# A change to a kernel

A Trainium2 kernel in raw Bass. Each change is traced through the code before it is run; then its result is given, and at the end why.

## The inputs

From the reference program:

~~~python
D_MODEL = 1024
BATCH = 1
SEQ = 1024
DEPTH = 1
DEC_BATCH = 1
DEC_SEQ = 1024
PAST_LEN = 128
MIX_W = D_MODEL
POOL_W = MIX_W // 2
N_POOL = 4
POOL_GROUP = POOL_W // N_POOL
POOL_WINDOWS = (2, 4, 8, 16)
HEAD_DIM = 64
N_HEADS = (MIX_W - POOL_W) // HEAD_DIM
N_KV = 2
GROUP = N_HEADS // N_KV
Q_W = N_HEADS * HEAD_DIM
KV_W = N_KV * HEAD_DIM
IN_W = POOL_W + Q_W + 2 * KV_W
AX_DIM = HEAD_DIM // 2
ROPE_THETA = 10000.0
GRID_W = 64
Q_BLOCK = 128
D_FF = ((8 * D_MODEL // 3 + 255) // 256) * 256
PLE_DIM = 256
EPS = 1e-6
kernel_name = "hybrid_pool_gqa_axial_encoder"
_drawn_inputs = setup_inputs
def setup_inputs(seed: int = 0) -> dict:
    key = jax.random.key(seed)
    ks = jax.random.split(key, 24)
    f32 = jnp.float32
    def nrm(k, shape, scale):
        return jax.random.normal(k, shape, f32) * scale
    def gain(k, shape):
        return 1.0 + 0.05 * jax.random.normal(k, shape, f32)
    return {
        "x_prompt": nrm(ks[0], (BATCH, SEQ, D_MODEL), 1.0),
        "x_sample": nrm(ks[1], (DEC_BATCH, DEC_SEQ, D_MODEL), 1.0),
        "p_prompt": nrm(ks[2], (DEPTH, BATCH, SEQ, PLE_DIM), 1.0),
        "p_sample": nrm(ks[3], (DEPTH, DEC_BATCH, DEC_SEQ, PLE_DIM), 1.0),
        "ln_mix_pre": gain(ks[4], (DEPTH, D_MODEL)),
        "ln_mix_post": gain(ks[5], (DEPTH, D_MODEL)),
        "w_in": nrm(ks[6], (DEPTH, D_MODEL, IN_W), D_MODEL ** -0.5),
        "pool_w": nrm(ks[7], (DEPTH, N_POOL, POOL_GROUP, POOL_GROUP), POOL_GROUP ** -0.5),
        "pool_scale": gain(ks[8], (DEPTH, POOL_W)),
        "q_norm": gain(ks[9], (DEPTH, HEAD_DIM)),
        "k_norm": gain(ks[10], (DEPTH, HEAD_DIM)),
        "w_out": nrm(ks[11], (DEPTH, MIX_W, D_MODEL), MIX_W ** -0.5),
        "ln_ffn_pre": gain(ks[12], (DEPTH, D_MODEL)),
        "ln_ffn_post": gain(ks[13], (DEPTH, D_MODEL)),
        "w_gate": nrm(ks[14], (DEPTH, D_MODEL, D_FF), D_MODEL ** -0.5),
        "w_up": nrm(ks[15], (DEPTH, D_MODEL, D_FF), D_MODEL ** -0.5),
        "w_down": nrm(ks[16], (DEPTH, D_FF, D_MODEL), D_FF ** -0.5),
        "w_ple_proj": nrm(ks[17], (DEPTH, PLE_DIM, D_MODEL), PLE_DIM ** -0.5),
        "w_ple_gate": nrm(ks[18], (DEPTH, D_MODEL, D_MODEL), D_MODEL ** -0.5),
        "b_ple_gate": nrm(ks[19], (DEPTH, D_MODEL), 0.02),
    }
def setup_inputs(seed=0):
    import zlib
    import numpy as np
    out = dict(_drawn_inputs(seed))
    spreads = {}
    factors = {'q_norm': 8.0, 'k_norm': 8.0, 'b_ple_gate': 29.053}
    for name, (base, spread) in spreads.items():
        noise = np.random.default_rng([zlib.crc32(name.encode()), seed]).standard_normal(out[name].shape)
        drawn = base * np.exp(spread * noise) if base else spread * noise
        out[name] = __import__('jax').numpy.asarray(drawn.astype(out[name].dtype))
    for name, factor in factors.items():
        out[name] = (out[name] * factor).astype(out[name].dtype)
    return out
~~~

## The kernel

This version passes the check below. Parts that the changes do not touch are left out, as marked.

~~~python
import itertools
from collections import namedtuple
from contextlib import ExitStack, contextmanager
import numpy as np
import concourse.bass as bass
from concourse import mybir
F32 = mybir.dt.float32
F32R = mybir.dt.float32r
BF16 = mybir.dt.bfloat16
ALU = mybir.AluOpType
ACT = mybir.ActivationFunctionType
AX = mybir.AxisListType
P = 128
D = 1024
SEQ = 1024
NSEQ = 2
KT = D // P
NT = SEQ // P
# ... lines 19 to 28 left out
IN_W = POOL_W + Q_W + 2 * KV_W
GRID_W = 64
ROPE_THETA = 10000.0
DFF = 2816
PLE = 256
EPS = 1e-6
CH = 512
NCH = NSEQ * SEQ // CH
NP = 7
# ... lines 38 to 40 left out
FORM = (0, 2, 1, 4, 5, 3, 6)
NJ = DFF // P // 2
DPART = (3, 3, 3, 2)
DPART0 = (0, 3, 6, 9)
KG = KT // 2
Unit = namedtuple("Unit", "n seq down j part q nk fill")
def ffn_units():
    out = []
    for s in range(NSEQ):
        for j in range(NJ):
            out.append(Unit(len(out), s, False, j, 0, 0, KG, 5 * s))
        for part in range(len(DPART)):
            for q in range(2):
                out.append(Unit(len(out), s, True, 0, part, q, DPART[part], 5 * s + 1 + part))
    return out
UNITS = ffn_units()
NU = len(UNITS)
NST = NU * NP
LASTP = len(DPART) - 1
FIRST_OF = {u.fill: u.n for u in reversed(UNITS)}
NG = NJ
# ... lines 62 to 68 stand in the diff
    counts = [0]
    for u in UNITS:
        counts.append(counts[-1] + (3 if u.down and u.part else 0))
    return counts
POOL_ADDS = pool_add_counts()
def fill_pieces(f):
    nk = UNITS[FIRST_OF[f]].nk
# ... lines 76 to 82 stand in the diff
        POST_SQ = len(USES)
        USES += [("piece", 0)] * KT
        POST_X2 = len(USES)
        USES += [("row", n) for n in range(KT) for _ in range(2)]
# ... lines 87 to 93 stand in the diff
    def by(self, ins, n=1):
        ins.then_inc(self.sem, n)
        self.count += n
    @property
    def value(self):
# ... lines 99 to 110 left out
def misc_schedule():
# ... lines 112 to 121 left out
    return {k: n for n, k in enumerate(order)}
# ... lines 123 to 126 left out
POOL_STEPS = 2 * sum(n + 5 for n in range(NPOOL)) + 2 * (NH - 1) + 2 * (NT // 2)
AB_STEPS = 13
V_STEPS = 138
def encoder_layer(nc, x, p, ident_d, cos_d, sin_d, edge_d, g_mix_pre, g_mix_post, w_in, pool_w,
                  pool_scale, q_norm, k_norm, w_out, g_ffn_pre, g_ffn_post, w_gate, w_up, w_down,
# ... lines 132 to 138 stand in the diff
    with top:
        def sem(name):
            return top.enter_context(nc.semaphore(name))
        def sb(stack, name, shape, dt=F32):
            return stack.enter_context(nc.sbuf_tensor(name, shape, dt))
        ps = top.enter_context(nc.psum_tensor("ps", [P, 8, 512], F32))
# ... lines 145 to 154 left out
        waited = {e: sem(f"waited_{n}") for n, e in enumerate(
# ... lines 156 to 220 left out
        forms = sb(s_d, "forms", [P, 4, KG, P])
# ... lines 222 to 228 left out
        two = ExitStack()
        s_reg = ExitStack()
        reg = sb(s_reg, "reg", [P, KG, NP, 2, CH], F32R)
# ... lines 232 to 246 left out
        yrow = sb(s_ple, "yrow", [P, 2, NT, P])
        xr = sb(s_ple, "xr", [P, 2, SEQ])
        fb = sb(s_ple, "fb", [P, KT, SEQ])
        xb = sb(s_ple, "xb", [P, 2, SEQ])
        sqb = sb(s_ple, "sqb", [P, SEQ])
# ... lines 252 to 258 stand in the diff
        g11 = sb(two, "g11", [P, CH])
        stg = sb(two, "stg", [P, 3, 2 * CH])
        sumsq = sb(two, "sumsq", [P, SEQ])
        s_sum = ExitStack()
        sumhl = sb(s_sum, "sumhl", [P, 2, CH], F32R)
        s_sum.close()
        rnorm = sb(two, "rnorm", [P, SEQ])
        two.close()
        S = {n: sem(n) for n in (
# ... lines 268 to 274 left out
            "xd_in0", "xd_in1", "gains_in", "a_turned", "c_hi", "c_split", "mix_c0", "mix_done",
            "m_sum", "m_root", "mix_read", "x1_ready", "x1_sum", "x1_root", "h2_ready", "x1_turned", "x1_out",
            "h2_turned", "h2_out", "x1_stored", "h2_forms", "h2_st0", "h2_st1",
            "eps_set", "ones_set",
            "raw_w0", "raw_w1", "w_sums", "w_hi", "w_split", "step_done", "op_hi", "op_split",
# ... lines 280 to 305 stand in the diff
            if k < 2 or k >= KT:
                return raw[:, k % 2, 0:(IN_W if k < KT else D)], f"raw_in{k % 2}"
            if k < KT - 3:
                return early[:, k - 2, :], f"strip_in{k}"
            at = (k - KT + 3) * IN_W
            return heads[:].rearrange("p t h d -> p (t h d)")[:, at:at + IN_W], f"strip_in{k}"
# ... lines 312 to 317 left out
        def _(sp):
            def const(dst, src):
                sp.dma_start(dst, src).then_inc(consts_in, 16)
            def rows_in(n, slot):
                sp.dma_start(xs_a[:, slot, :], x[DS(n), :, :].rearrange("t p d -> p (t d)"))\
                    .then_inc(S[f"xa_in{slot}"], 16)
            def strip(k):
                src = w_in[k * P:(k + 1) * P, :] if k < KT else w_out[(k - KT) * P:(k - KT + 1) * P, :]
                dst, name = strip_place(k)
                sp.dma_start(dst, src).then_inc(S[name], 16)
# ... lines 328 to 344 left out
            with sp.Fori(0, NSEQ) as g:
# ... lines 346 to 369 left out
                def store(t, c, o):
                    n = g * NT + t
                    sp.wait_ge(S["x1_out"], n + 1)
                    sp.dma_start(x1t_d[DS(c), :, :, o:o + P].rearrange("c p k n -> p (c k) n"),
                                 x1t[:]).then_inc(S["x1_stored"], 16)
                def store_forms(t):
                    o, b = (t - NT // 2) * P, t % 2
                    sp.wait_ge(S["h2_forms"], g * (NT // 2) + t - NT // 2 + 1)
                    for m, rows in ((0, h2a[:, t - 4, 0:KG]), (5, h2a[:, t - 4, KG:KT]), (3, h2b[:, b, KG:KT]),
                                    (1, forms[:, 0]), (2, forms[:, 1]), (4, forms[:, 2]), (6, forms[:, 3])):
                        sp.dma_start(h2f_d[DS(g), :, m, :, o:o + P].rearrange("g p k n -> p (g k) n"),
                                     rows).then_inc(S[f"h2_st{b}"], 16)
                for t in range(NT):
# ... lines 383 to 386 left out
                    else:
                        rows_in((g * NT + NT + t % 2) % (NSEQ * NT), t % 2)
                    store(t, 2 * g + t // 4, (t % 4) * P)
                    if t > NT // 2:
                        store_forms(t - 1)
                store_forms(NT - 1)
                for k in range(KT - 3):
# ... lines 394 to 414 stand in the diff
                    if kind == "piece":
                        sp.wait_ge(S["stg_free"], PIECES[use - 2])
                    else:
                        sp.wait_ge(S["x2_out"], 16 * (n + 1))
                dst = stg[:, use % 3, 0:src.shape[1] * src.shape[2]]
                sp.dma_start(dst.rearrange("p (k n) -> p k n", n=src.shape[2]), src)\
# ... lines 421 to 446 stand in the diff
                             ev[:, tile]).then_inc(S[f"ev_out{tile}"], 16)
            def norm_in(u, i):
                if 1 <= u.j <= 3 and i in (0, 2, 4) and 3 * (u.j - 1) + i // 2 < KT:
                    n = 3 * (u.j - 1) + i // 2
                    if n == 0:
                        for k in range(3):
                            sp.wait_ge(S[f"ev_out{k}"], 16 * EV_OUT[k][FIRST_OF[5]])
                    stage_in(POST_SQ + n, f_d[0, :, n, :].rearrange("p (t n) -> p t n", t=2))
                if 6 <= u.j <= 9:
                    n = 2 * (u.j - 6) + (i >= 3)
                    if i in (0, 3):
                        stage_in(POST_X2 + 2 * n, f_d[0, :, n, :].rearrange("p (t n) -> p t n", t=2))
                        stage_in(POST_X2 + 2 * n + 1, x1t_d[0:2, :, n, :].rearrange("c p n -> p c n"))
                    if i in (2, 5):
                        sp.wait_ge(S["x2_sum"], n + 1)
                        sp.dma_start(x2_d[0, :, n, :], stg[:, (POST_X2 + 2 * n) % 3, :]).then_inc(S["x2_out"], 16)
            sp.wait_ge(S["x1_stored"], NSEQ * NT * 16)
# ... lines 464 to 473 stand in the diff
                for i in range(NP):
# ... lines 475 to 501 stand in the diff
                            fill_in(f, m)
            u = UNITS[-1]
            f_out(u, 0, "c_end", 0, 1)
            f_out(u, 2, "d_end", KG, 0)
            for k in range(3):
                sp.wait_ge(S[f"ev_out{k}"], 16 * EV_OUT[k][NU])
            sp.wait_ge(S["step_done"], NST)
# ... lines 509 to 565 left out
        def _(pool):
# ... lines 567 to 572 left out
            with repeat(pool, NSEQ, {step: POOL_STEPS}) as g:
                stages[pool] = (g, 0)
                stage_end(pool)
                def windows(job):
# ... lines 577 to 599 left out
                    at = 8 if hf == 0 else 512
# ... lines 601 to 609 left out
                    nc.gpsimd.tensor_tensor(mt_hl[:, 1, :], m[:, 8:520], mt_hl[:, 0, :].bitcast(F32),
                                            ALU.subtract).then_inc(S["m_ready"], 1)
                def add_parts(hc):
                    h, half = hc // 2, hc % 2
                    pool.wait_ge(S["misc_free"], g * NMISC + MISC[("o", hc)] + 1)
                    nc.gpsimd.tensor_tensor(heads[:, 4 * half:4 * half + 4, h, :], oparts[:, 0],
                                            oparts[:, 1], ALU.add).then_inc(S["o_added"], 1)
                def q_split(h, half):
# ... lines 618 to 620 left out
                    rows = heads[:, 4 * half:4 * half + 4, h, :]
                    go(nc.gpsimd.tensor_copy(qh[:, half, :, 0, :].bitcast(F32R), rows))
                    nc.gpsimd.tensor_tensor(qh[:, half, :, 1, :], rows, qh[:, half, :, 0, :],
                                            ALU.subtract).then_inc(S["qh_ready"], 1)
# ... lines 625 to 641 left out
                pool.dma_start(gpost[:], g_mix_post.partition_broadcast(P)).then_inc(S["gains_in"], 16)
                pool.dma_start(gffn[:], g_ffn_pre.partition_broadcast(P)).then_inc(S["gains_in"], 16)
                for t in range(NT // 2, NT):
# ... lines 645 to 649 left out
                    alone(pool)
                    nc.gpsimd.tensor_tensor(forms[:, 2], hi[:, KG:KT], hi[:, 0:KG], ALU.subtract)
                    go(nc.gpsimd.tensor_tensor(forms[:, 0], hi[:, 0:KG], lo[:, 0:KG], ALU.subtract))
                    go(nc.gpsimd.tensor_tensor(forms[:, 1], hi[:, KG:KT], forms[:, 0], ALU.subtract))
                    nc.gpsimd.tensor_tensor(forms[:, 3], lo[:, KG:KT], forms[:, 1], ALU.subtract)\
# ... lines 655 to 675 stand in the diff
                ins.then_inc(S["w_sums"], 1)
            def forms_of(u, which):
                n = NG * u.seq + u.j
                if which == 0:
                    pool.wait_ge(S["ff_done"], 4 * n + 3)
                    ins = nc.gpsimd.tensor_tensor(ev[:, 1, 1], ev[:, 1, 0], ev[:, 2, 0], ALU.subtract)
                elif which == 1:
                    pool.wait_ge(S["t_done"], 4 * n + 1)
                    ins = nc.gpsimd.tensor_tensor(ev[:, 2, 0], ev[:, 2, 0], g11[:], ALU.subtract)
                elif which == 2:
                    pool.wait_ge(S["t_done"], 4 * n + 2)
                    ins = nc.gpsimd.tensor_tensor(ev[:, 2, 1], ev[:, 1, 0], ev[:, 2, 0], ALU.subtract)
                else:
                    pool.wait_ge(S["ff_done"], 4 * n + 4)
                    pool.wait_ge(S["t_done"], 4 * n + 3)
                    ins = nc.gpsimd.tensor_tensor(ev[:, 0, 1], ev[:, 0, 0], ev[:, 2, 1], ALU.subtract)
                ins.then_inc(S["t_done"], 1)
            def add_base(u, which):
                pool.wait_ge(S["b_sum"], u.n + 1)
                t = acc[:, acc_at(u, (0, 2, 3)[which])]
                nc.gpsimd.tensor_tensor(t, t, ev[:, 0], ALU.add).then_inc(S["acc_sum"], 1)
            for which in range(4):
                if which == 3:
                    pool.wait_ge(S["w_split"], 2)
                sums(UNITS[0], which)
            for u in UNITS:
                nxt = UNITS[u.n + 1] if u.n + 1 < NU else None
                for i in range(NP):
# ... lines 704 to 714 left out
                    if not u.down and u.seq == 1 and 6 <= u.j <= 9 and i in (2, 5):
# ... lines 716 to 719 left out
                        nc.gpsimd.tensor_tensor(t, t, r, ALU.add).then_inc(S["x2_sum"], 1)
            for n in range(KT):
                pool.wait_ge(S["x2_scaled"], KT + n + 1)
                pool.wait_ge(S[f"xb_in{n % 2}"], 16 * (n // 2 + 1))
                nc.gpsimd.tensor_tensor(fb[:, n], fb[:, n], xb[:, n % 2], ALU.add).then_inc(S["fx_done"], 1)
        @block.tensor
        def _(pe):
# ... lines 727 to 741 left out
            with pe.Fori(0, NSEQ) as g:
# ... lines 743 to 749 left out
                def first_columns():
                    for k in range(KT):
                        pe.wait_ge(S["strip_split"], g * 16 + k + 1)
                        for out, at, n in ((ps[:, 4, 0:2 * KV_W], POOL_W + Q_W, 2 * KV_W),
# ... lines 754 to 757 left out
                            if k == KT - 1:
                                last.then_inc(S["u_done" if at == 0 else "kv_done"], 1)
# ... lines 760 to 870 left out
                def turn_a(t):
                    n = g * NT + t
                    pe.wait_ge(S["c_split"], n)
                    rows = heads[:, t].rearrange("p h d -> p (h d)")
# ... lines 875 to 892 left out
                def turn_back(t, which):
# ... lines 894 to 900 left out
                    src = (x1, h2)[which]
                    for k in range(KT):
                        last = turn(ps[:, 5 + k // 4, (k % 4) * P:(k % 4 + 1) * P], src[:, k * P:(k + 1) * P])
                    last.then_inc(S[("x1_turned", "h2_turned")[which]], 1)
# ... lines 905 to 921 left out
                turn_x(NT)
                turn_back(NT - 1, 1)
                stage_end(pe)
            def product(u, i):
# ... lines 926 to 932 stand in the diff
                    for k in range(u.nk):
                        for n, (a, e) in enumerate(((0, 0), (0, 1), (1, 0))):
                            last = nc.tensor.matmul(
                                ps[:, 2 * chain + m, :], ring[:, st % 3, a, m, k * P:(k + 1) * P],
                                reg[:, k, i, e, :], start=OPENS[i] and k == 0 and n == 0,
                                stop=k == u.nk - 1 and n == 2, skip_group_check=not OPENS[i])
                last.then_inc(S["step_done"], 1)
            def token_sums(t, src, bank):
                for e in range(2):
                    last = mm(ps[:, bank, :], ones[:], src[:, e, :], e == 0, e == 1)
# ... lines 943 to 1004 left out
            for n, done in enumerate(("a_end", "b_sum", "c_end", "d_end")):
                pe.wait_ge(S[done], NU)
# ... lines 1007 to 1015 left out
        def _(act):
            copy = lambda out, src, **k: nc.scalar.activation(out, src, ACT.Copy, **k)
# ... lines 1018 to 1031 left out
            def turned_hi(n, s):
                act.wait_ge(S["x_turned"], n + 1)
                act.wait_ge(S["q_done"], n + 1)
                copy(ht[:, s, 0].rearrange("p k n -> p (k n)"), pair(0)).then_inc(S["ht_hi"], 1)
# ... lines 1036 to 1038 left out
            with act.Fori(0, NSEQ) as g:
                stages[act] = (g, 0)
                def strip(k):
                    src, landed = strip_place(k)
                    act.wait_ge(S[landed], strips_landed(g, k))
                    if k < KT:
                        ins = copy(win[:, 0, k, :], src, scale=gin[:, k:k + 1])
                    elif k < KT + 4:
                        ins = copy(wout_a[:, 0, k - KT, :], src)
                    else:
                        ins = copy(wout_b[:, 0, k - KT - 4, :], src)
# ... lines 1050 to 1099 left out
                def q_out(h, half):
# ... lines 1101 to 1103 left out
                    copy(qs[:, h % 2, half * 512:(half + 1) * 512], ps[:, 7, :]).then_inc(S["misc_free"], 1)
                def o_out(hc):
# ... lines 1106 to 1108 left out
                    copy(ot[:], ps[:, 6, :]).then_inc(S["o_out"], 1)
# ... lines 1110 to 1158 left out
                def x1_out(t):
                    n = g * NT + t
                    act.wait_ge(S["x1_turned"], n + 1)
                    act.wait_ge(S["x1_stored"], n * 16)
                    copy(x1t[:].rearrange("p k n -> p (k n)"), pair(5)).then_inc(S["x1_out"], 1)
                def h2_out(t):
# ... lines 1165 to 1170 left out
                    at = h2a[:, t] if t < NT // 2 else h2b[:, b]
                    copy(at.rearrange("p k n -> p (k n)"), pair(5)).then_inc(S["h2_out"], 1)
# ... lines 1173 to 1188 left out
                post_b(NT - 1)
                x1_out(NT - 1)
                turned_hi(g * NT + NT, 0)
                h2_out(NT - 1)
                stage_end(act)
# ... lines 1194 to 1202 stand in the diff
            def fill_hi(f, i):
                u = UNITS[FIRST_OF[f]]
                if f:
                    act.wait_ge(S["step_done"], NP * (u.n - 1) + i + 1)
                for n, (k, size) in enumerate(fill_pieces(f)):
                    use = FILL_USE[f] + i * len(fill_pieces(f)) + n
                    act.wait_ge(S[f"stg_in{use % 3}"], 16 * (use // 3 + 1))
                    if f == 5 and k == 2:
                        act.wait_ge(S[("d_sum", "a_end", "c_end", "d_end")[i % 4]], u.n - (1 if i < 4 else 0))
                    copy(reg[:, k:k + size, i, 0, :],
                         stg[:, use % 3, 0:size * CH].rearrange("p (k n) -> p k n", n=CH)).then_inc(S["op_hi"], 1)
            def silu(u, which):
                n = NG * u.seq + u.j
                if which == 0:
                    act.wait_ge(S["step_done"], NP * u.n + 5)
                    if n:
                        act.wait_ge(S["t_done"], 4 * n)
                        act.wait_ge(S["g11_out"], 16 * n)
                    out, src = g11[:], ps[:, 0, :]
                else:
# ... lines 1223 to 1232 stand in the diff
                if 1 <= u.j <= 3 and i in (1, 3, 5) and 3 * (u.j - 1) + i // 2 < KT:
                    use = POST_SQ + 3 * (u.j - 1) + i // 2
                    act.wait_ge(S[f"stg_in{use % 3}"], 16 * (use // 3 + 1))
                    nc.scalar.activation(stg[:, use % 3, :], stg[:, use % 3, :], ACT.Square).then_inc(S["f_sq"], 1)
                if u.j == 5 and i == 0:
# ... lines 1238 to 1240 left out
            for st in range(-4, NST + 1):
                u, i = UNITS[min(max(st, 0) // NP, NU - 1)], st % NP
                inside = 0 <= st < NST
                if inside and i == 2:
                    middle(u)
                if st + 2 < NST and st >= -1:
                    weights_hi(st + 2)
                if st and i == 0:
# ... lines 1249 to 1266 stand in the diff
                b = m % 2
                act.wait_ge(S[f"ple_in{b}"], 32 * (m // 2 + 1))
                if m >= 2:
                    act.wait_ge(S["proj_done"], m - 1)
                copy(gsp[:, b, 0], graw[:, b])
                copy(psp[:, b, 0], praw[:, b]).then_inc(S["g_hi"], 1)
# ... lines 1273 to 1279 left out
            def y_rows(m):
# ... lines 1281 to 1284 left out
                copy(yrow[:, b].rearrange("p t n -> p (t n)"), pair(6)).then_inc(S["y_out"], 1)
            tile_hi(0)
            for k in range(KT):
                use = PLE_USE + k
                act.wait_ge(S[f"stg_in{use % 3}"], 16 * (use // 3 + 1))
                copy(x2r[:, k, 0], stg[:, use % 3, :]).then_inc(S["x2_hi"], 1)
            for m in range(2 * KT):
# ... lines 1292 to 1294 left out
                if m == KT - 1:
                    for k in range(KT):
# ... lines 1297 to 1301 left out
                        copy(x2r[:, k, 0], fb[:, k]).then_inc(S["x2_hi"], 1)
# ... lines 1303 to 1322 left out
        def _(dve):
# ... lines 1324 to 1337 left out
            def head_sums(src, h, done):
                a = tmp_a[:, 0:h, :]
                go(V.tensor_tensor(a, src, src, ALU.mult))
                V.tensor_reduce(small[:, 6:6 + h], a, AX.X, ALU.add).then_inc(done, 1)
            def head_norm_rope(src, h, gain, t, out, rooted, n):
# ... lines 1343 to 1347 left out
                two = lambda ap: ap.rearrange("p h (d e) -> p h d e", e=2)
# ... lines 1349 to 1366 left out
            with repeat(dve, NSEQ, {step: V_STEPS}) as g:
# ... lines 1368 to 1431 left out
                for half in range(2):
                    rows = heads[:, 4 * half:4 * half + 4, 0, :]
# ... lines 1434 to 1438 left out
                for s in range(NSTEP):
# ... lines 1440 to 1442 left out
                    for half in range(2):
                        dve.wait_ge(S["p_hi"], 2 * (g * NSTEP + s) + half + 1)
                        at = (slice(None), (s // 4) % 2, slice(None), slice(4 * half, 4 * half + 4),
# ... lines 1446 to 1483 left out
                dve.wait_ge(S["gains_in"], 32 * (g + 1))
# ... lines 1485 to 1496 left out
            def weights_lo(st):
                u, i = UNITS[st // NP], st % NP
                dve.wait_ge(S["w_hi"], st + 1)
                V.tensor_tensor(ring_block(u, st, 1), weight_source(u, i), f(ring_block(u, st, 0)),
                                ALU.subtract).then_inc(S["w_split"], 1)
            def fill_lo(fill, i):
                pieces = fill_pieces(fill)
                for n, (k, size) in enumerate(pieces):
                    use = FILL_USE[fill] + i * len(pieces) + n
                    dve.wait_ge(S["op_hi"], FILL_PIECE[fill] + i * len(pieces) + n + 1)
# ... lines 1507 to 1510 left out
                dve.sem_inc(S["op_split"], 1)
            flat = lambda ap: ap.rearrange("p x n -> p (x n)")
            def g_tile(u):
                dve.wait_ge(S["a_mid"], u.n + 1)
                dve.wait_ge(S["step_done"], NP * u.n + 2)
                V.tensor_tensor(flat(ev[:, 0]), flat(ev[:, 0]), pair(2), ALU.add).then_inc(S["b_sum"], 1)
            def c22_middle(u):
                dve.wait_ge(S["step_done"], NP * u.n + 3)
# ... lines 1519 to 1527 left out
                if not u.down or u.part == LASTP:
                    dve.wait_ge(S["ev_out1"], 16 * EV_OUT[1][u.n])
                    dve.wait_ge(S["t_done"], 4 * NG * (u.seq + 1) if u.down else 4 * (NG * u.seq + u.j))
                V.tensor_tensor(flat(out), flat(base), pair(4), ALU.add).then_inc(S["c_mid"], 1)
            def c22_end(u):
                dve.wait_ge(S["step_done"], NP * u.n + 4)
                dve.wait_ge(S["c_mid"], u.n + 1)
                t = acc[:, acc_at(u, 0)] if u.down and u.part < LASTP else ev[:, 1]
                V.tensor_tensor(flat(t), flat(t), pair(6), ALU.add).then_inc(S["d_sum"], 1)
            def c11_end(u):
                dve.wait_ge(S["step_done"], NP * u.n + 5)
# ... lines 1539 to 1544 left out
                V.tensor_tensor(flat(out), flat(t), pair(0), ALU.add).then_inc(S["a_end"], 1)
            def c12_end(u):
                dve.wait_ge(S["step_done"], NP * u.n + 6)
# ... lines 1548 to 1558 left out
                V.tensor_tensor(flat(out), flat(base), pair(4), ALU.add).then_inc(S["c_end"], 1)
            def c21_end(u):
                dve.wait_ge(S["step_done"], NP * u.n + 7)
# ... lines 1562 to 1572 left out
                V.tensor_tensor(flat(out), flat(base), pair(6), ALU.add).then_inc(S["d_end"], 1)
            def gated(u, which):
                n = NG * u.seq + u.j
                dve.wait_ge(S["silu"], 4 * n + which + 1)
                if which == 0:
                    V.tensor_tensor(g11[:], g11[:], ps[:, 1, :], ALU.mult).then_inc(S["ff_done"], 1)
                    dve.wait_ge(S["ff_done"], 4 * n + 1)
                    dve.sem_inc(S["a_end"], 1)
# ... lines 1581 to 1586 stand in the diff
                    .then_inc(S["sum_split"], 1)
            def norm_step(u, i):
                if 1 <= u.j <= 4 and (u.j, i) != (1, 0) and i in (0, 2, 4):
                    n = 3 * (u.j - 1) + i // 2 - 1
                    if n < KT:
                        use = POST_SQ + n
                        dve.wait_ge(S["f_sq"], n + 1)
                        if n == 0:
                            go(V.tensor_copy(sumsq[:], stg[:, use % 3, :]))
# ... lines 1596 to 1606 left out
                if 6 <= u.j <= 9 and i in (1, 4):
                    n = 2 * (u.j - 6) + (i == 4)
                    use = POST_X2 + 2 * n
                    dve.wait_ge(S[f"stg_in{use % 3}"], 16 * (use // 3 + 1))
# ... lines 1611 to 1614 left out
            for st in range(-4, NST + 1):
                u, i = UNITS[min(max(st, 0) // NP, NU - 1)], st % NP
                inside = 0 <= st < NST
                before = UNITS[st // NP - 1] if st > 0 and i == 0 else None
# ... lines 1619 to 1622 left out
                if inside and i == 3:
                    c22_middle(u)
                if inside and i == 4:
                    c22_end(u)
                if inside and i == 5 and u.down and u.part:
                    c11_end(u)
                if inside and i == 6:
                    c12_end(u)
                if st + 2 < NST and st >= -1:
# ... lines 1632 to 1637 stand in the diff
                if inside and not u.down and i == 6:
# ... lines 1639 to 1646 stand in the diff
                b = m % 2
                dve.wait_ge(S["g_hi"], m + 1)
                V.tensor_tensor(gsp[:, b, 1], graw[:, b], f(gsp[:, b, 0]), ALU.subtract)
                V.tensor_tensor(psp[:, b, 1], praw[:, b], f(psp[:, b, 0]), ALU.subtract).then_inc(S["g_split"], 1)
            def tokens_lo(s):
                dve.wait_ge(S["pp_hi"], s + 1)
                for k in range(2):
                    last = V.tensor_tensor(pturn[:, k, 1], pair(2 + 2 * k), f(pturn[:, k, 0]), ALU.subtract)
                last.then_inc(S["pp_split"], 1)
            def y_sum(m):
# ... lines 1657 to 1666 left out
                V.tensor_tensor(t, t, xr[:, n % 2] if s == 0 else fb[:, n], ALU.add).then_inc(S["y_ready"], 1)
            tile_lo(0)
            for k in range(KT):
                use = PLE_USE + k
# ... lines 1671 to 1675 left out
            for m in range(2 * KT):
# ... lines 1677 to 1688 left out
                if m in (2, 3):
                    for k in range(4 * m - 8, 4 * m - 4):
                        dve.wait_ge(S["f_sq"], KT + k + 1)
                        if k == 0:
                            ins = V.tensor_copy(sumsq[:], sqb[:])
                        else:
                            dve.wait_ge(S["sq_done0"], k)
                            ins = V.tensor_tensor(sumsq[:], sumsq[:], sqb[:], ALU.add)
                        ins.then_inc(S["sq_done0"], 1)
                if m == 4:
                    dve.wait_ge(S["sq_done0"], KT)
                    go(V.tensor_copy(plehl[:, :, 0], sumsq[:].rearrange("p (t n) -> p t n", t=2)))
                    V.tensor_tensor(plehl[:, :, 1], sumsq[:].rearrange("p (t n) -> p t n", t=2),
                                    f(plehl[:, :, 0]), ALU.subtract).then_inc(S["sum_split"], 1)
# ... lines 1703 to 1727 left out
def kernel(x_prompt, x_sample, p_prompt, p_sample, ln_mix_pre, ln_mix_post, w_in, pool_w, pool_scale,
# ... lines 1729 to 1734 left out
    rows = lambda a, b, n: np.concatenate([np.asarray(a).reshape(NT, P, n), np.asarray(b).reshape(NT, P, n)])
# ... lines 1736 to 1750 left out
~~~

## The check

Each version is built for the chip and then run in the instruction-level simulator with its race detector on. The run must end, and the outputs must be finite and agree with the reference within bounds. A version can fail by a data race, a semaphore race, a deadlock, NaN or inf, wrong values, a read of memory that it has not written, or a refusal by the build. The simulator fills memory that was never written with NaN and refuses most reads of bytes that still belong to an earlier tile. The race detector takes semaphore waits and drains, with what follows from them, as order. Queue order serves between TensorE's matmuls and transposes, except in the row-tile case below; on another engine it does not order a compute instruction's write after an earlier compute instruction's read, whatever the distance. It also counts as data races, when nothing orders them, two engines on one PSUM bank and 32-partition quadrant, reads included; two matmuls from different row tiles of one tiling mode into one bank and quadrant; and two Pool instructions in which different Q7 cores both read or both write the same 16 partitions, the cores being counted from each operand's start partition. A wait on an engine's compute instruction covers its earlier compute instructions. Most reads of SBUF or PSUM bytes last written under another tensor's name are refused, padding included.

## Change 1, to the kernel above

~~~diff
--- before.py
+++ after.py
@@ -62,7 +62,7 @@
 def evict_counts(k):
     counts = [0]
     for u in UNITS:
-        counts.append(counts[-1] + (1 if not u.down else (1, 1, 2)[k] if u.part == LASTP else 0))
+        counts.append(counts[-1] + ((0, 1, 1)[k] if not u.down else (1, 1, 2)[k] if u.part == LASTP else 0))
     return counts
 EV_OUT = tuple(evict_counts(k) for k in range(3))
 def pool_add_counts():
@@ -76,7 +76,7 @@
     return [(k, min(2, nk - k)) for k in range(0, nk, 2)]
 FILL_USE = {}
 USES = []
-for _f in range(10):
+for _f in (0, 5):
     FILL_USE[_f] = len(USES)
     USES += [("piece", 0)] * (NP * len(fill_pieces(_f)))
     if _f == 5:
@@ -87,7 +87,10 @@
 PLE_USE = len(USES)
 USES += [("piece", 0)] * KT
 PIECES = tuple(itertools.accumulate([0] + [kind == "piece" for kind, _ in USES]))
-FILL_PIECE = tuple(itertools.accumulate([0] + [NP * len(fill_pieces(f)) for f in range(10)]))
+FILL_PIECE = {0: 0, 5: NP * len(fill_pieces(0))}
+HI_USES = 5
+def hi_landed(slot, uses):
+    return 16 * len(range(slot, uses, 3))
 class Signal:
     def __init__(self, sem, start=0):
         self.sem, self.base, self.count = sem, start, 0
@@ -132,7 +135,7 @@
                   w_proj, w_pgate, b_pgate, y):
     x1t_d = nc.dram_tensor("x1_turned", (NCH, P, KT, CH), F32, kind="Internal").ap()
     h2f_d = nc.dram_tensor("h2_forms", (NSEQ, P, NP, KG, CH), F32, kind="Internal").ap()
-    fff_d = nc.dram_tensor("ff_forms", (NSEQ, P, NP, NJ, CH), F32, kind="Internal").ap()
+    fff_d = nc.dram_tensor("ff_forms", (NSEQ, P, NP, NJ, 2, CH), F32R, kind="Internal").ap()
     f_d = nc.dram_tensor("f_turned", (NSEQ, P, KT, SEQ), F32, kind="Internal").ap()
     x2_d = nc.dram_tensor("x2_turned", (NSEQ, P, KT, SEQ), F32, kind="Internal").ap()
     top = ExitStack()
@@ -252,7 +255,8 @@
         plehl = sb(s_ple, "plehl", [P, 2, 2, CH], F32R)
         s_ple.close()
         sb(two, "reg_all", [P, KG * NP * 2 * CH + 2 * CH])
-        wraw = sb(two, "wraw", [P, 2, 8 * CH])
+        wraw = sb(two, "wraw", [P, 3, 4 * CH])
+        fhi = sb(two, "fhi", [P, 3, 2, CH], F32R)
         ws = sb(two, "ws", [P, 2, 2, CH])
         ring = sb(two, "ring", [P, 3, 2, 2, CH], F32R)
         ev = sb(two, "ev", [P, 3, 2, CH])
@@ -280,26 +284,38 @@
             "stg_in0", "stg_in1", "stg_in2", "stg_free",
             "a_mid", "b_sum", "c_mid", "d_sum", "a_end", "c_end", "d_end", "acc_sum",
             "silu", "ff_done", "t_done", "g11_out", "ev_out0", "ev_out1", "ev_out2",
+            "f_hi", "f_lo", "raw_w2",
             "f_sq", "sum_split", "sum_done", "sum_root", "inv_done", "x2_scaled", "x2_sum", "x2_out",
             "ple_in0", "ple_in1", "xr_in0", "xr_in1", "p_in", "pp_turned", "pp_hi", "pp_split",
             "g_hi", "g_split", "gate_done", "proj_done", "sig_done", "prod_done", "y_ready",
             "y_turned", "y_out", "y_st0", "y_st1", "x2_hi", "x2_split", "x2_free", "fb_in", "xb_in0", "xb_in1",
             "sq_done0", "fx_done",
             "pads_set")}
+        later = {**{f"op_in{i}": ("strip_in" + str(i + 2), 48 if i < 3 else 32) for i in range(6)},
+                 "op_in6": ("xd_in0", 16 * NT), "fhi_out0": ("xd_in1", 16 * NT),
+                 "fhi_out1": ("x1_stored", 16 * NSEQ * NT), "fhi_out2": ("gains_in", 32 * NSEQ)}
+        def on(name):
+            return S[later[name][0]]
+        def at_least(name, n):
+            return on(name), later[name][1] + n
         DS = lambda i, n=1: bass.ds(i, n)
-        gate_view = lambda b: wraw[:, b].rearrange("p (x h m k n) -> p x h m k n", x=2, h=2, m=2, k=KG)
-        down_view = lambda b: wraw[:, b].rearrange("p (h m k x n) -> p h m k x n", h=2, m=2, k=KG, x=2)
+        half_at = lambda u, m: (2 * u.n + m) % 3
+        gate_view = lambda u, m: wraw[:, half_at(u, m)].rearrange("p (h x k n) -> p h x k n", x=2, h=2, k=KG)
+        down_view = lambda u, m: wraw[:, half_at(u, m)].rearrange("p (h k x n) -> p h k x n", h=2, k=KG, x=2)
         def raw_block(u, nh, m):
             if u.down:
-                return down_view(u.n % 2)[:, nh, m, 0:u.nk].rearrange("p k x n -> p x k n")
-            return gate_view(u.n % 2)[:, :, nh, m]
+                return down_view(u, m)[:, nh, 0:u.nk].rearrange("p k x n -> p x k n")
+            return gate_view(u, m)[:, nh]
         def sum_block(u, which):
             return ws[:, which].rearrange("p x (k n) -> p x k n", n=P)[:, :, 0:u.nk]
         def ring_block(u, st, half):
             return ring[:, st % 3, half].rearrange("p x (k n) -> p x k n", n=P)[:, :, 0:u.nk]
         def weight_source(u, i):
-            return (raw_block(u, 0, 0), sum_block(u, 1), sum_block(u, 0), raw_block(u, 1, 0),
+            return (raw_block(u, 0, 0), sum_block(u, 1), raw_block(u, 1, 0), sum_block(u, 0),
                     raw_block(u, 0, 1), sum_block(u, 1), raw_block(u, 1, 1))[i]
+        def half_landed(u, m):
+            h = 2 * u.n + m
+            return S[f"raw_w{h % 3}"], sum(16 * (2 if UNITS[v // 2].down else 4) for v in range(h % 3, h + 1, 3))
         def acc_at(u, block):
             return 4 * u.q + block
         def strip_place(k):
@@ -394,21 +410,24 @@
                     sp.wait_ge(S[strip_place(k)[1]], (g + 1) * (5 if k < 2 else 1) * 16 + 16)
                     alone(sp)
                 stage_end(sp)
-            def weights_in(u):
-                b = u.n % 2
-                if u.n >= 2:
-                    sp.wait_ge(S["w_split"], NP * (u.n - 1))
+            def weights_in(u, m):
+                if u.n:
+                    before = 2 * u.n + m - 3
+                    if before >= 0:
+                        sp.wait_ge(S["w_split"], NP * (before // 2) + (NP if before % 2 else 3))
+                landed = S[f"raw_w{half_at(u, m)}"]
                 for nh in range(2):
-                    for m in range(2):
-                        if u.down:
-                            r0, c0 = (NJ * m + DPART0[u.part]) * P, (KG * nh + 2 * u.q) * P
-                            rows = w_down[r0:r0 + u.nk * P, c0:c0 + 2 * P].rearrange("(k p) n -> p k n", p=P)
-                            at = down_view(b)[:, nh, m, 0:u.nk].rearrange("p k x n -> p k (x n)")
-                        else:
-                            c0 = (u.j + NJ * nh) * P
-                            rows = (w_gate, w_up)[m][:, c0:c0 + P].rearrange("(k p) n -> p k n", p=P)
-                            at = gate_view(b)[:, m, nh].rearrange("p m k n -> p (m k) n")
-                        sp.dma_start(at, rows).then_inc(S[f"raw_w{b}"], 16)
+                    if u.down:
+                        r0, c0 = (NJ * m + DPART0[u.part]) * P, (KG * nh + 2 * u.q) * P
+                        sp.dma_start(down_view(u, m)[:, nh, 0:u.nk].rearrange("p k x n -> p k (x n)"),
+                                     w_down[r0:r0 + u.nk * P, c0:c0 + 2 * P].rearrange("(k p) n -> p k n", p=P))\
+                            .then_inc(landed, 16)
+                    else:
+                        c0 = (u.j + NJ * nh) * P
+                        for x, w in enumerate((w_gate, w_up)):
+                            sp.dma_start(gate_view(u, m)[:, nh, x],
+                                         w[m * KG * P:(m + 1) * KG * P, c0:c0 + P]
+                                         .rearrange("(k p) n -> p k n", p=P)).then_inc(landed, 16)
             def stage_in(use, src):
                 if use >= 3:
                     kind, n = USES[use - 3]
@@ -421,26 +440,42 @@
                     .then_inc(S[f"stg_in{use % 3}"], 16)
             def fill_in(f, i):
                 s, part = divmod(f, 5)
+                if part:
+                    k0, nk = DPART0[part - 1], DPART[part - 1]
+                    sp.wait_ge(S["step_done"], NP * (FIRST_OF[f] - 1) + i + 1)
+                    sp.dma_start(reg[:, 0:nk, i].rearrange("p k e n -> p k (e n)"),
+                                 fff_d[s, :, FORM[i], k0:k0 + nk].rearrange("p k e n -> p k (e n)"))\
+                        .then_inc(on(f"op_in{i}"), 16)
+                    return
                 for n, (k, size) in enumerate(fill_pieces(f)):
-                    if part:
-                        k += DPART0[part - 1]
-                    src = (fff_d if part else h2f_d)[s, :, FORM[i], k:k + size, :]
-                    stage_in(FILL_USE[f] + i * len(fill_pieces(f)) + n, src)
+                    stage_in(FILL_USE[f] + i * len(fill_pieces(f)) + n, h2f_d[s, :, FORM[i], k:k + size, :])
             def forms_landed(f):
                 s, part = divmod(f, 5)
                 pairs = DPART0[part - 1] + DPART[part - 1]
-                for k in range(3):
+                for k in (1, 2):
                     sp.wait_ge(S[f"ev_out{k}"], 16 * EV_OUT[k][FIRST_OF[5 * s] + pairs])
                 sp.wait_ge(S["g11_out"], 16 * (NG * s + pairs))
-            def ff_out(u, which):
+                for k in range(3):
+                    sp.wait_ge(*at_least(f"fhi_out{k}", hi_landed(k, HI_USES * (NG * s + pairs))))
+            def ff_rows(u, at, forms, e):
+                return fff_d[u.seq, :, at:at + forms, u.j, e, :]
+            def hi_out(u, r):
                 n = NG * u.seq + u.j
-                if which == 3:
-                    sp.wait_ge(S["ff_done"], 4 * n + 1)
-                    sp.dma_start(fff_d[u.seq, :, FORM[0], u.j, :], g11[:]).then_inc(S["g11_out"], 16)
-                    return
-                sp.wait_ge(S["t_done"], 4 * n + (4, 1, 3)[which])
-                at = (5, 3, 1)[which]
-                sp.dma_start(fff_d[u.seq, :, at:at + 2, u.j, :], ev[:, which]).then_inc(S[f"ev_out{which}"], 16)
+                slot = (HI_USES * n + r) % 3
+                if r < 4:
+                    sp.wait_ge(S["f_hi"], 4 * n + r + 1)
+                else:
+                    sp.wait_ge(S["f_lo"], 4 * n + 4)
+                at, forms, e = ((0, 1, 0), (3, 2, 0), (1, 2, 0), (5, 2, 0), (5, 2, 1))[r]
+                src = fhi[:, slot] if forms == 2 else fhi[:, slot, 0:1]
+                sp.dma_start(ff_rows(u, at, forms, e), src).then_inc(on(f"fhi_out{slot}"), 16)
+            def lo_out(u, r):
+                n = NG * u.seq + u.j
+                sp.wait_ge(S["f_lo"], 4 * n + r + 1)
+                if r == 0:
+                    sp.dma_start(ff_rows(u, 0, 1, 1), g11[:].bitcast(F32R).unsqueeze(1)).then_inc(S["g11_out"], 16)
+                else:
+                    sp.dma_start(ff_rows(u, (0, 3, 1)[r], 2, 1), ev[:, r].bitcast(F32R)).then_inc(S[f"ev_out{r}"], 16)
             def f_out(u, tile, done, row, half):
                 sp.wait_ge(S[done], u.n + 1)
                 sp.dma_start(f_d[u.seq, :, row + 2 * u.q:row + 2 * u.q + 2, half * CH:(half + 1) * CH],
@@ -464,10 +499,11 @@
             for b in range(2):
                 sp.wait_ge(S[f"h2_st{b}"], 32 * NP * NSEQ)
                 sp.wait_ge(S[f"xa_in{b}"], (NSEQ * (NT // 2) + 1) * 16)
-            weights_in(UNITS[0])
+            for m in range(2):
+                weights_in(UNITS[0], m)
             for i in range(2):
                 fill_in(0, i)
-            weights_in(UNITS[1])
+            weights_in(UNITS[1], 0)
             for i in range(2, NP):
                 fill_in(0, i)
             for u in UNITS:
@@ -475,27 +511,31 @@
                     if u.n and i == 0:
                         before = UNITS[u.n - 1]
                         if not before.down:
-                            ff_out(before, 1)
-                            ff_out(before, 2)
+                            for r in range(3):
+                                hi_out(before, r)
+                            lo_out(before, 0)
+                            lo_out(before, 1)
                         elif before.part == LASTP:
                             f_out(before, 0, "c_end", 0, 1)
                     if u.n and i == 1:
                         if not before.down:
-                            ff_out(before, 0)
+                            lo_out(before, 2)
+                            hi_out(before, 3)
+                            hi_out(before, 4)
                         elif before.part == LASTP:
                             f_out(before, 2, "d_end", KG, 0)
                     if u.down and u.part == LASTP and i == 5:
                         f_out(u, 1, "d_sum", KG, 1)
                     if u.down and u.part == LASTP and i == 6:
                         f_out(u, 2, "a_end", 0, 0)
-                    if not u.down and i == 6:
-                        ff_out(u, 3)
+                    if i == 1 and u.n + 1 < NU:
+                        weights_in(UNITS[u.n + 1], 1)
                     if i == 5 and u.n + 2 < NU:
-                        weights_in(UNITS[u.n + 2])
+                        weights_in(UNITS[u.n + 2], 0)
                     if not u.down and u.seq == 1:
                         norm_in(u, i)
                     for f, n in FIRST_OF.items():
-                        m = NP * u.n + i + 5 - NP * n
+                        m = NP * u.n + i + (6 if f % 5 else 5) - NP * n
                         if f and 0 <= m < NP:
                             if m == 0 and f % 5:
                                 forms_landed(f)
@@ -655,21 +695,22 @@
                         .then_inc(S["h2_forms"], 1)
                 stage_end(pool)
             def sums(u, which):
-                b, n = u.n % 2, u.n
+                n = u.n
                 s0, s1 = sum_block(u, 0), sum_block(u, 1)
                 if which == 0:
-                    pool.wait_ge(S[f"raw_w{b}"], 64 * (n // 2 + 1))
+                    pool.wait_ge(*half_landed(u, 0))
                     if n:
-                        pool.wait_ge(S["w_split"], NP * (n - 1) + 3)
-                    ins = nc.gpsimd.tensor_tensor(s0, raw_block(u, 1, 0), raw_block(u, 1, 1), ALU.add)
+                        pool.wait_ge(S["w_split"], NP * (n - 1) + 4)
+                    ins = nc.gpsimd.tensor_tensor(s0, raw_block(u, 0, 0), raw_block(u, 1, 0), ALU.subtract)
                 elif which == 1:
+                    pool.wait_ge(*half_landed(u, 1))
                     if n:
                         pool.wait_ge(S["w_split"], NP * (n - 1) + 6)
                     pool.wait_ge(S["w_sums"], 4 * n + 1)
-                    ins = nc.gpsimd.tensor_tensor(s1, s0, raw_block(u, 0, 0), ALU.subtract)
+                    ins = nc.gpsimd.tensor_tensor(s1, raw_block(u, 1, 1), s0, ALU.subtract)
                 elif which == 2:
-                    ins = nc.gpsimd.tensor_tensor(raw_block(u, 1, 0), raw_block(u, 0, 0), raw_block(u, 1, 0),
-                                                  ALU.subtract)
+                    ins = nc.gpsimd.tensor_tensor(raw_block(u, 1, 0), raw_block(u, 1, 0), raw_block(u, 1, 1),
+                                                  ALU.add)
                 else:
                     pool.wait_ge(S["w_split"], NP * n + 2)
                     ins = nc.gpsimd.tensor_tensor(s1, raw_block(u, 0, 1), s1, ALU.subtract)
@@ -926,7 +967,10 @@
                 st, chain = NP * u.n + i, CHAIN[i]
                 pe.wait_ge(S["w_split"], st + 1)
                 if FIRST_OF[u.fill] == u.n:
-                    pe.wait_ge(S["op_split"], NP * u.fill + i + 1)
+                    if u.down:
+                        pe.wait_ge(*at_least(f"op_in{i}", 16 * (4 * u.seq + u.part + 1)))
+                    else:
+                        pe.wait_ge(S["op_split"], NP * u.seq + i + 1)
                 pe.wait_ge(S[("a_end", "b_sum", "c_end", "d_end", "a_mid", "c_mid", "d_sum")[i]],
                            u.n + (0 if OPENS[i] else 1))
                 for m in range(2):
@@ -1194,9 +1238,9 @@
             def weights_hi(st):
                 u, i = UNITS[st // NP], st % NP
                 if i in (0, 4, 6):
-                    act.wait_ge(S[f"raw_w{u.n % 2}"], 64 * (u.n // 2 + 1))
+                    act.wait_ge(*half_landed(u, i > 0))
                 else:
-                    act.wait_ge(S["w_sums"], 4 * u.n + {1: 2, 2: 1, 3: 3, 5: 4}[i])
+                    act.wait_ge(S["w_sums"], 4 * u.n + {1: 2, 2: 3, 3: 1, 5: 4}[i])
                 if st >= 3:
                     act.wait_ge(S["step_done"], st - 2)
                 copy(ring_block(u, st, 0), weight_source(u, i)).then_inc(S["w_hi"], 1)
@@ -1223,10 +1267,23 @@
                     act.wait_ge(S[("d_sum", "c_end", "d_end")[which - 1]], u.n + 1)
                     out = src = ev[:, (1, 2, 0)[which - 1], 0]
                 nc.scalar.activation(out, src, ACT.Silu).then_inc(S["silu"], 1)
+            def ff_hi(u, r):
+                n = NG * u.seq + u.j
+                use = HI_USES * n + r
+                slot = use % 3
+                act.wait_ge(*at_least(f"fhi_out{slot}", hi_landed(slot, use)))
+                if r == 0:
+                    act.wait_ge(S["ff_done"], 4 * n + 1)
+                    copy(fhi[:, slot, 0], g11[:]).then_inc(S["f_hi"], 1)
+                    return
+                act.wait_ge(S["t_done"], 4 * n + (3, 3, 4)[r - 1])
+                copy(fhi[:, slot].rearrange("p x n -> p (x n)"), ev[:, (1, 2, 0)[r - 1]].rearrange("p x n -> p (x n)"))\
+                    .then_inc(S["f_hi"], 1)
             def middle(u):
                 act.wait_ge(S["step_done"], NP * u.n + 1)
                 act.wait_ge(S["d_end"], u.n)
                 act.wait_ge(S["ev_out0"], 16 * EV_OUT[0][u.n])
+                act.wait_ge(S["f_lo"], 4 * (NG * (u.seq + 1) if u.down else NG * u.seq + u.j))
                 act.wait_ge(S["acc_sum"], POOL_ADDS[u.n])
                 copy(ev[:, 0].rearrange("p x n -> p (x n)"), pair(0)).then_inc(S["a_mid"], 1)
             def norm_step(u, i):
@@ -1249,18 +1306,23 @@
                     before = UNITS[st // NP - 1]
                     if st > 0 and not before.down:
                         silu(before, 3)
+                        ff_hi(before, 1)
+                        ff_hi(before, 2)
+                if inside and u.n and i == 1 and not UNITS[u.n - 1].down:
+                    ff_hi(UNITS[u.n - 1], 3)
                 if inside and not u.down and i == 5:
                     silu(u, 0)
                     silu(u, 1)
                 if inside and not u.down and i == 6:
+                    ff_hi(u, 0)
                     silu(u, 2)
                 if inside and u.down and u.part == 0 and i == 5:
                     act.wait_ge(S["step_done"], NP * u.n + 5)
                     copy(acc[:, acc_at(u, 1)].rearrange("p x n -> p (x n)"), pair(0)).then_inc(S["a_end"], 1)
                 if inside and not u.down and u.seq == 1:
                     norm_step(u, i)
-                for f, n in FIRST_OF.items():
-                    m = st + 4 - NP * n
+                for f in (0, 5):
+                    m = st + 4 - NP * FIRST_OF[f]
                     if 0 <= m < NP:
                         fill_hi(f, m)
             def tile_hi(m):
@@ -1581,6 +1643,23 @@
                 else:
                     t = ev[:, (1, 2, 0)[which - 1]]
                     V.tensor_tensor(t[:, 0], t[:, 0], t[:, 1], ALU.mult).then_inc(S["ff_done"], 1)
+            def ff_lo(u, r):
+                n = NG * u.seq + u.j
+                slot = (HI_USES * n + r) % 3
+                dve.wait_ge(S["f_hi"], 4 * n + r + 1)
+                if r == 0:
+                    dve.wait_ge(S["t_done"], 4 * n + 2)
+                    V.tensor_tensor(g11[:].bitcast(F32R), g11[:], f(fhi[:, slot, 0]), ALU.subtract)\
+                        .then_inc(S["f_lo"], 1)
+                    return
+                src = flat(ev[:, (1, 2, 0)[r - 1]])
+                dve.wait_ge(S["t_done"], 4 * n + (3, 4, 4)[r - 1])
+                out = src.bitcast(F32R)
+                if r == 3:
+                    use = HI_USES * n + 4
+                    dve.wait_ge(*at_least(f"fhi_out{use % 3}", hi_landed(use % 3, use)))
+                    out = flat(fhi[:, use % 3])
+                V.tensor_tensor(out, src, f(flat(fhi[:, slot])), ALU.subtract).then_inc(S["f_lo"], 1)
             def sum_halves(t, out):
                 go(V.tensor_copy(out[:, 0], sumsq[:, t * CH:(t + 1) * CH]))
                 V.tensor_tensor(out[:, 1], sumsq[:, t * CH:(t + 1) * CH], f(out[:, 0]), ALU.subtract)\
@@ -1632,6 +1711,11 @@
                     weights_lo(st + 2)
                 if before and not before.down:
                     gated(before, 3)
+                    ff_lo(before, 0)
+                    ff_lo(before, 1)
+                if inside and u.n and i == 1 and not UNITS[u.n - 1].down:
+                    ff_lo(UNITS[u.n - 1], 2)
+                    ff_lo(UNITS[u.n - 1], 3)
                 if inside and not u.down and i == 5:
                     gated(u, 0)
                     gated(u, 1)
@@ -1639,8 +1723,8 @@
                     gated(u, 2)
                 if inside and not u.down and u.seq == 1:
                     norm_step(u, i)
-                for fill, n in FIRST_OF.items():
-                    m = st + 4 - NP * n
+                for fill in (0, 5):
+                    m = st + 4 - NP * FIRST_OF[fill]
                     if 0 <= m < NP:
                         fill_lo(fill, m)
             def tile_lo(m):
~~~

### Trace

1. The hunks in order.
- `evict_counts`: gate units count (0,1,1).
- `USES`, `FILL_USE`, `FILL_PIECE`: only fills 0 and 5. `hi_landed` is new.
- `fff_d` gains a hi/lo axis and becomes F32R.
- `wraw` becomes three half slots; `fhi` [P,3,2,CH] is new.
- Semaphores `f_hi`, `f_lo`, `raw_w2` are new; `later` reuses older ones.
- Weight views, `weight_source`, `half_landed`, `weights_in`, `sums` and `weights_hi` follow the halves.
- `fill_in`, `forms_landed`, `hi_out`, `lo_out` and the sp schedule: down fills go by DMA straight into `reg`.
- `product` waits on `op_in`.
- ACT: `ff_hi`, and an `f_lo` wait in `middle`. DVE: `ff_lo`.

2. Weight algebra. Old: s0=r10+r11, s1=s0-r00, r10:=r00-r10. New: s0=r00-r10, s1=r11-s0=r11-r00+r10, r10:=r10+r11. Entries 2 and 3 of `weight_source` swap accordingly, so all seven values are unchanged. `s0` is last read at i=3, and its rewrite waits for `NP * (n - 1) + 4`. The in-place write of r10 follows a wait on `4 * n + 1`, which covers sum 0. Values and reuse agree.

3. Half slots. Halves 0,1,2,3 take slots 0,1,2,0. Half 3 waits for w_split 3: r00 and r10 are used by i=0 and i=2, and i=2 waits for three sums. Half 4 waits for w_split 7. Half size is 2*2*4*128=2048=4*CH for both views. Slot 0 with two gate halves counts 64, then 128; a down half adds 32. `half_landed` gives these sums.

4. Space. In bytes, the `two` list grows from 219136 (118784+32768+8192+24576+12288+2048+12288+4096+4096) to 223232: `wraw` loses 8192 and `fhi` adds 12288. That is 6144 below 229376. The constants outside this list are left out, so the total cannot be formed. No refusal is shown.

5. Reused semaphores. The loop's last wait gives strips 2..4 the value (1+1)*16+16=48. Strips 5..7 have base 32, x1_stored has 256, and gains_in has 2*32=64; these match `later` as far as the loads are printed. The `xd_in` loads are in left-out lines. Each `op_in` has one DMA in flight: fill (s,part) brings it to base+16*(4s+part+1), and the next waits for `step_done` of its last reader.

6. Direct fills. Fill 1 begins at unit 10, i=1, and m=0 waits for `step_done` 71. It writes `reg[:, 0:3, 0]`, F32R from F32R, with no cast. The source rows are written by `hi_out` and `lo_out`, and `forms_landed` waits for both ev sets, g11 and all five hi uses of each pair. Fill 4 needs pairs=11, all issued by then. DRAM order closes here.

7. In-place lows. `ff_lo(…,0)` overwrites g11 after f_hi and t_done 4n+2, so Pool's form 1 has read it. ev1 waits for t_done 3 (form 2 reads it), ev2 for t_done 4 (form 3). ev0 is not overwritten; `middle` waits for f_lo before ACT rewrites it. Stores of ev1, ev2 and g11 have count waits before the next writes that are printed. These buffers close.

8. The `fhi` slots. For n=0 the uses are 0,1,2,3,4 in slots 0,1,2,0,1. Who reads a slot? The DMA of `hi_out`, and DVE in `ff_lo`, through `f(flat(fhi[:, slot]))` or `f(fhi[:, slot, 0])`. The next writer waits only for `at_least(f"fhi_out{slot}", hi_landed(slot, use))`, which is the DMA. `hi_out` itself waits only for f_hi. So use 0's DMA can land without `ff_lo(u,0)` having read.

9. Across units this closes. Use 5 (n=1, r=0, slot 2) follows `middle` of unit 1, which waits for f_lo 4 and so covers every DVE read of unit 0. Does it close inside a unit? `ff_hi(before,3)` runs at i=1 of unit 1, before that unit's `middle` at i=2. It writes slot 0 after t_done 4 and the DMA of use 0. t_done 4 waits for ff_done 4, from `gated(before, 3)`, which stands before `ff_lo(before, 0)` on DVE. A wait on it covers earlier instructions, not the later read.

10. Other ACT waits before that write: `weights_hi(10)` waits for w_sums 5 and `step_done` 8. Step 7 on PE needs w_split 8, issued by DVE at st=5. That also precedes `ff_lo`. On sp, hi_out 0,1,2 are issued before `lo_out` 0 and 1, so the DMA brings no f_lo order. Printed lines leave ACT's write of slot 0 and DVE's read of slot 0 unordered.

11. The same on DVE alone. `ff_lo(before,1)` reads slot 1 at i=0. `ff_lo(before,3)` writes slot 1 at i=1, for use 4. Its waits are f_hi 4, t_done 4 and use 1's DMA; none names f_lo 2. The intervening `weights_lo(10)` waits for w_hi 11, traced in step 10. The check does not let DVE's queue order a write after an earlier read.

12. One closure could come from Pool: its placement of forms and sums is left out. If form 3 stood behind `sums(nxt, 0)`, whose wait is w_split NP*1+4=11 from DVE's st=8, both pairs would be ordered. No printed line shows this placement. The wait for w_sums 3 moved a step earlier as well; whether Pool reaches sum 2 in time depends on the same left-out lines.

13. Weighing. Values, halves, store counts and fills close. What stays open is `fhi` reuse within a unit: slot 0 (ACT writes over DVE's read) and slot 1 (DVE writes over its own read), met at the first gate unit. Wrong values would need unlucky timing, whereas the detector needs only the missing order. A Pool stall at the left-out lines is a weaker possibility. The forecast is a data race on `fhi`, with some room for an order hidden in Pool's schedule.

Verdict before the run: it fails with a data race (chance of passing: 38 in 100).

### Result

The version was refused by the build.

~~~text
ValueError: only gpsimd can initiate dmas that cast (dtypes that differ, or float32r to float32r), but attempted to cast in_=AP(tensor=SBTensorHandle(name='fhi', shape=VecI64([128, 3, 2, 512]), dtype=dt.float32r, base_partition=0, manual_sbuf_range=None, manual_base_name=None, donated_from=None), offset=0, ap=[[3072, 128], [512, 1], [1, 512]], const_val=None, runtime_checks=(), dep_tracking_offset=None) to out=AP(tensor=DRamTensorHandle(name='ff_forms', shape=VecI64([2, 128, 7, 11, 2, 512]), dtype=dt.float32r, base_partition=0, manual_sbuf_range=None, manual_base_name=None, donated_from=None), offset=0, ap=[[78848, 128], [11264, 1], [1, 512]], const_val=None, runtime_checks=(), dep_tracking_offset=None)
  line 1832, in kernel: encoder_layer(nc, **args, y=y)
  line 333, in encoder_layer: @block.sync
  line 515, in _: hi_out(before, r)
  line 471, in hi_out: sp.dma_start(ff_rows(u, at, forms, e), src).then_inc(on(f"fhi_out{slot}"), 16)
~~~

## Trying a fix

The build refuses a DMA issued from `sp` that counts as a cast. Both ends named in the message, `fhi` [128, 3, 2, 512] and `ff_forms` [2, 128, 7, 11, 2, 512], are float32r, and the message counts float32r to float32r as a cast that only gpsimd may start. The stop is `hi_out(before, r)`, but the F32R declaration of `fff_d` set it off: `lo_out` bitcasts g11 and ev to match it, and `fill_in` copies it into F32R `reg`. Step 6 wrongly took F32R to F32R for no cast. The halves are already rounded when ACT and DVE write them, so the transfers need only move the same bytes. A repair must give every such DMA F32 at both ends. Declaring `fff_d` F32 and viewing the SBUF ends as F32 does that and leaves the queue and its waits alone.

~~~diff
--- before.py
+++ after.py
@@ -136,5 +136,5 @@
     x1t_d = nc.dram_tensor("x1_turned", (NCH, P, KT, CH), F32, kind="Internal").ap()
     h2f_d = nc.dram_tensor("h2_forms", (NSEQ, P, NP, KG, CH), F32, kind="Internal").ap()
-    fff_d = nc.dram_tensor("ff_forms", (NSEQ, P, NP, NJ, 2, CH), F32R, kind="Internal").ap()
+    fff_d = nc.dram_tensor("ff_forms", (NSEQ, P, NP, NJ, 2, CH), F32, kind="Internal").ap()
     f_d = nc.dram_tensor("f_turned", (NSEQ, P, KT, SEQ), F32, kind="Internal").ap()
     x2_d = nc.dram_tensor("x2_turned", (NSEQ, P, KT, SEQ), F32, kind="Internal").ap()
@@ -444,5 +444,5 @@
                     k0, nk = DPART0[part - 1], DPART[part - 1]
                     sp.wait_ge(S["step_done"], NP * (FIRST_OF[f] - 1) + i + 1)
-                    sp.dma_start(reg[:, 0:nk, i].rearrange("p k e n -> p k (e n)"),
+                    sp.dma_start(reg[:, 0:nk, i].rearrange("p k e n -> p k (e n)").bitcast(F32),
                                  fff_d[s, :, FORM[i], k0:k0 + nk].rearrange("p k e n -> p k (e n)"))\
                         .then_inc(on(f"op_in{i}"), 16)
@@ -469,12 +469,12 @@
                 at, forms, e = ((0, 1, 0), (3, 2, 0), (1, 2, 0), (5, 2, 0), (5, 2, 1))[r]
                 src = fhi[:, slot] if forms == 2 else fhi[:, slot, 0:1]
-                sp.dma_start(ff_rows(u, at, forms, e), src).then_inc(on(f"fhi_out{slot}"), 16)
+                sp.dma_start(ff_rows(u, at, forms, e), src.bitcast(F32)).then_inc(on(f"fhi_out{slot}"), 16)
             def lo_out(u, r):
                 n = NG * u.seq + u.j
                 sp.wait_ge(S["f_lo"], 4 * n + r + 1)
                 if r == 0:
-                    sp.dma_start(ff_rows(u, 0, 1, 1), g11[:].bitcast(F32R).unsqueeze(1)).then_inc(S["g11_out"], 16)
+                    sp.dma_start(ff_rows(u, 0, 1, 1), g11[:].unsqueeze(1)).then_inc(S["g11_out"], 16)
                 else:
-                    sp.dma_start(ff_rows(u, (0, 3, 1)[r], 2, 1), ev[:, r].bitcast(F32R)).then_inc(S[f"ev_out{r}"], 16)
+                    sp.dma_start(ff_rows(u, (0, 3, 1)[r], 2, 1), ev[:, r]).then_inc(S[f"ev_out{r}"], 16)
             def f_out(u, tile, done, row, half):
                 sp.wait_ge(S[done], u.n + 1)
~~~

All four kinds of transfer through `fff_d` now have F32 at both ends, so none casts; sizes, counts and waits stay as they were. A new risk is a build rule on F32R matmul operands that a DMA wrote as F32. The larger risk was hidden by the refusal: steps 10 and 11 leave the reuse of `fhi` inside a unit unordered on printed lines, so a data race may now show. That makes a pass less likely than not. Chance of passing: 32 in 100.

The patched version stopped with an error in the simulator.

~~~text
RuntimeError: Attempt to update semaphore #165 gains_in but it's being used by a software dma
~~~

### A second try, on top of the first

The cast refusal is gone; the run now stops on a fault that it hid: an update of semaphore #165, `gains_in`, which a software DMA uses. Pool's `pool.dma_start(gpost[:], ...)` and the `gffn` load count on it, and `later` lends it to `fhi_out2`, so `hi_out` on `sp` adds to it. The DMAs of `fhi_out2` can take a semaphore that Pool's DMAs never touched. `h2_st0` fits: `sp` alone raises it on printed lines, two tiles of seven stores per sequence, and `sp` waits for its final 32 * NP * NSEQ = 448 before any fill. Its lent increments therefore follow all those that earlier waits count. A new name could strain the semaphore budget. The stop says nothing of steps 10 and 11, so waits on `f_lo` close that `fhi` reuse too.

~~~diff
--- before.py
+++ after.py
@@ -294,5 +294,5 @@
         later = {**{f"op_in{i}": ("strip_in" + str(i + 2), 48 if i < 3 else 32) for i in range(6)},
                  "op_in6": ("xd_in0", 16 * NT), "fhi_out0": ("xd_in1", 16 * NT),
-                 "fhi_out1": ("x1_stored", 16 * NSEQ * NT), "fhi_out2": ("gains_in", 32 * NSEQ)}
+                 "fhi_out1": ("x1_stored", 16 * NSEQ * NT), "fhi_out2": ("h2_st0", 32 * NP * NSEQ)}
         def on(name):
             return S[later[name][0]]
@@ -1278,4 +1278,6 @@
                     return
                 act.wait_ge(S["t_done"], 4 * n + (3, 3, 4)[r - 1])
+                if r == 3:
+                    act.wait_ge(S["f_lo"], 4 * n + 1)
                 copy(fhi[:, slot].rearrange("p x n -> p (x n)"), ev[:, (1, 2, 0)[r - 1]].rearrange("p x n -> p (x n)"))\
                     .then_inc(S["f_hi"], 1)
@@ -1658,4 +1660,5 @@
                 if r == 3:
                     use = HI_USES * n + 4
+                    dve.wait_ge(S["f_lo"], 4 * n + 2)
                     dve.wait_ge(*at_least(f"fhi_out{use % 3}", hi_landed(use % 3, use)))
                     out = flat(fhi[:, use % 3])
~~~

`h2_st0` is raised only by DMAs from `sp`, and its base of 448 is waited for before the fills, so the `fhi_out2` counts stay exact. The waits for f_lo 4n+1 and 4n+2 order slots 0 and 1 after their DVE reads; DVE issues both at the earlier step, so no cycle arises. What is left is risk in the `xd_in` bases and Pool's order, which rest on left-out lines. A pass is more likely than not. Chance of passing: 68 in 100.

The patched version passed the check.

The run confirms the F32 transfers with `fhi_out2` on `h2_st0`; the patched version was not run on a chip. Both stops are cured for the check and the change is kept. No run tested the two `f_lo` waits alone; they may add order that Pool's left-out schedule already gives. The first try's "A repair must" is too strong: the message lets gpsimd start such a DMA. That only DMAs from `sp` raise `h2_st0` is read from printed lines; the left-out lines are not shown.

## Why change 1 failed

Two rules decide. First, the Trainium skill's page on DMA says that a float32r source is read as float32, so a float32r destination always casts, and that casts belong to GpSimd's queue alone. Equal dtypes at both ends are therefore no proof of a plain copy. Before the change, `fff_d` was F32, its stores left `g11` and `ev` as F32, and the high halves of the forms reached `reg` through F32 `stg` and a compute copy by ACT.

Second, the simulator refused to let another updater raise a semaphore that a software DMA uses, although Pool's loads into `gpost` and `gffn` were complete by then, as DVE's wait for `32 * (g + 1)` shows. The count that `later` adds as a base does not lift this. The Trainium skill's page on DMA names DMAs issued from GpSimd as SWDGE and those from SP as HWDGE. Before the change, the printed lines raised `gains_in` only from Pool. The patches take both faults away: no DMA through `fff_d` has a float32r destination any more, and on printed lines `gains_in` is again raised only from Pool.

On a chip. The build refuses this version, so no program exists and nothing reaches a chip.

The trace in hindsight. Step 6 went wrong with "F32R from F32R, with no cast". The printed `fff_d` and `fhi` declarations and the `sp.dma_start` calls, set beside the DMA rule, show the refusal. Step 8 looked at `hi_out` only for order, and step 1 recorded "becomes F32R" without a legality check. Step 8's statement that `hi_out` waits only for f_hi holds for r below 4; the fifth store waits for f_lo 4n+4. Step 5 checked the count of `gains_in` but not which engine's DMAs had raised it; the two Pool loads that do so are printed.

Step 13 counted the fills as closed and forecast a data race. The verdict was right that the version fails but wrong about the kind, since the build refused it.

Whether the open order on `fhi` in steps 8 to 11 would have raced was not run: the patched version passed with the `f_lo` waits in place, and Pool's placement of the forms is left out.

To carry over. When a change makes a buffer float32r, check the issuing engine of each DMA that writes a float32r destination: even float32r to float32r counts as a cast, which only GpSimd may start. When it reuses a semaphore, check who raised it before, not only its final count.
